# Rebalancing of the causal depthwise-convolution taps between the Tensor, Vector and GpSimd engines

A Trainium2 kernel in raw Bass, reviewed for correctness before it was run.

## The reference

~~~python
import math
import jax, jax.numpy as jnp
from jax import lax
import numpy as np
D_MODEL = 1024
BATCH = 1
SEQ = 512
DEPTH = 1
CHUNK = 64
D_MIX = D_MODEL
D_SSM = D_MIX // 2
SSM_GROUP = 16
N_SSM_GROUPS = D_SSM // SSM_GROUP
SSM_STATE = 64
D_CONV = D_MIX - D_SSM
CONV_WIDTH = 31
D_IN_PROJ = D_SSM + 2 * D_CONV
PEER_HEADS = 8
PEER_KEYS = 128
PEER_EXPERTS = PEER_KEYS * PEER_KEYS
PEER_TOPK = 16
PEER_DKEY = 256
PEER_HALF = PEER_DKEY // 2
PEER_BLOCK = 128
EPS = 1e-6
DT_MIN = 0.001
DT_MAX = 0.1
kernel_name = "hybrid_s5_conformer_peer_block"
def rmsnorm(x, g):
    xf = x.astype(jnp.float32)
    out = xf * lax.rsqrt(jnp.mean(xf * xf, axis=-1, keepdims=True) + EPS) * g.astype(jnp.float32)
    return out.astype(x.dtype)
def s5_mixer(u, lam_re, lam_im, log_dt, b_re, b_im, c_re, c_im, d_skip, glu_w, glu_b):
    bsz, seq, _ = u.shape
    f32 = jnp.float32
    ug = u.astype(f32).reshape(bsz, seq, N_SSM_GROUPS, SSM_GROUP)
    lr = lam_re.astype(f32)
    li = lam_im.astype(f32)
    dt = jnp.exp(log_dt.astype(f32))[:, None]
    mag = jnp.exp(lr * dt)
    ang = li * dt
    lb_re = mag * jnp.cos(ang)
    lb_im = mag * jnp.sin(ang)
    num_re = lb_re - 1.0
    num_im = lb_im
    den = lr * lr + li * li
    f_re = (num_re * lr + num_im * li) / den
    f_im = (num_im * lr - num_re * li) / den
    br = b_re.astype(f32)
    bi = b_im.astype(f32)
    bb_re = f_re[..., None] * br - f_im[..., None] * bi
    bb_im = f_re[..., None] * bi + f_im[..., None] * br
    bu_re = jnp.einsum('blgh,gph->blgp', ug, bb_re)
    bu_im = jnp.einsum('blgh,gph->blgp', ug, bb_im)
    a_re = jnp.broadcast_to(lb_re[None, None], (1, seq, N_SSM_GROUPS, SSM_STATE))
    a_im = jnp.broadcast_to(lb_im[None, None], (1, seq, N_SSM_GROUPS, SSM_STATE))
    def combine(e1, e2):
        a1r, a1i, b1r, b1i = e1
        a2r, a2i, b2r, b2i = e2
        return (a1r * a2r - a1i * a2i,
                a1r * a2i + a1i * a2r,
                a2r * b1r - a2i * b1i + b2r,
                a2r * b1i + a2i * b1r + b2i)
    _, _, s_re, s_im = lax.associative_scan(combine, (a_re, a_im, bu_re, bu_im), axis=1)
    y = (jnp.einsum('blgp,ghp->blgh', s_re, c_re.astype(f32))
         - jnp.einsum('blgp,ghp->blgh', s_im, c_im.astype(f32))
         + d_skip.astype(f32).reshape(N_SSM_GROUPS, SSM_GROUP) * ug)
    y = jax.nn.gelu(y, approximate=False)
    gate = jnp.einsum('blgh,ghk->blgk', y, glu_w.astype(f32)) + glu_b.astype(f32).reshape(N_SSM_GROUPS, SSM_GROUP)
    y = y * jax.nn.sigmoid(gate)
    return y.reshape(bsz, seq, D_SSM).astype(u.dtype)
def conformer_conv(v, g, conv_w, conv_b, ln_g, ln_b):
    h = v * jax.nn.sigmoid(g)
    h = lax.conv_general_dilated(
        h, conv_w[:, None, :], window_strides=(1,), padding=[(CONV_WIDTH - 1, 0)],
        dimension_numbers=('NWC', 'WIO', 'NWC'), feature_group_count=D_CONV) + conv_b
    hf = h.astype(jnp.float32)
    mu = jnp.mean(hf, axis=-1, keepdims=True)
    var = jnp.mean(jnp.square(hf - mu), axis=-1, keepdims=True)
    hn = (hf - mu) * lax.rsqrt(var + EPS) * ln_g.astype(jnp.float32) + ln_b.astype(jnp.float32)
    return jax.nn.silu(hn).astype(v.dtype)
def peer_ffn(xn, w_q, sub_k1, sub_k2, u_tab, v_tab):
    bsz, seq, d = xn.shape
    xt = xn.reshape(-1, PEER_BLOCK, d)
    k1 = sub_k1.astype(jnp.float32)
    k2 = sub_k2.astype(jnp.float32)
    def block(xb):
        q = (xb @ w_q).astype(jnp.float32).reshape(PEER_BLOCK, PEER_HEADS, 2, PEER_HALF)
        s1 = jnp.einsum('thk,nk->thn', q[:, :, 0], k1)
        s2 = jnp.einsum('thk,nk->thn', q[:, :, 1], k2)
        v1, i1 = lax.top_k(s1, PEER_TOPK)
        v2, i2 = lax.top_k(s2, PEER_TOPK)
        cand = (v1[..., :, None] + v2[..., None, :]).reshape(PEER_BLOCK, PEER_HEADS, PEER_TOPK * PEER_TOPK)
        sc, ci = lax.top_k(cand, PEER_TOPK)
        e1 = jnp.take_along_axis(i1, ci // PEER_TOPK, axis=-1)
        e2 = jnp.take_along_axis(i2, ci % PEER_TOPK, axis=-1)
        eid = e1 * PEER_KEYS + e2
        gates = jax.nn.softmax(sc, axis=-1)
        u_sel = u_tab[eid]
        act = jax.nn.gelu(jnp.einsum('td,thkd->thk', xb, u_sel).astype(jnp.float32), approximate=False)
        w = (gates * act).astype(xb.dtype)
        return jnp.einsum('thk,thkd->td', w, v_tab[eid])
    out = lax.map(block, xt)
    return out.reshape(bsz, seq, d)
def setup_inputs(seed: int = 0) -> dict:
    key = jax.random.key(seed)
    ks = jax.random.split(key, 24)
    f32 = jnp.float32
    nrm = lambda k, shape, s: (jax.random.normal(k, shape, f32) * s).astype(f32)
    L_, G, P, H = DEPTH, N_SSM_GROUPS, SSM_STATE, SSM_GROUP
    x = jax.random.normal(ks[0], (BATCH, SEQ, D_MODEL), f32)
    norm1_g = 1.0 + nrm(ks[1], (L_, D_MODEL), 0.02)
    w_in = nrm(ks[2], (L_, D_MODEL, D_IN_PROJ), D_MODEL ** -0.5)
    lam_re = -0.5 + nrm(ks[3], (L_, G, P), 0.01)
    lam_im = math.pi * jnp.arange(P, dtype=f32)[None, None, :] + nrm(ks[4], (L_, G, P), 0.01)
    log_dt = jax.random.uniform(ks[5], (L_, G), f32, math.log(DT_MIN), math.log(DT_MAX))
    ssm_b_re = nrm(ks[6], (L_, G, P, H), (2.0 * H) ** -0.5)
    ssm_b_im = nrm(ks[7], (L_, G, P, H), (2.0 * H) ** -0.5)
    ssm_c_re = nrm(ks[8], (L_, G, H, P), (2.0 * P) ** -0.5)
    ssm_c_im = nrm(ks[9], (L_, G, H, P), (2.0 * P) ** -0.5)
    ssm_d = nrm(ks[10], (L_, D_SSM), 1.0)
    glu_w = nrm(ks[11], (L_, G, H, H), H ** -0.5)
    glu_b = nrm(ks[12], (L_, D_SSM), 0.02)
    conv_w = nrm(ks[13], (L_, CONV_WIDTH, D_CONV), CONV_WIDTH ** -0.5)
    conv_b = nrm(ks[14], (L_, D_CONV), 0.02)
    conv_ln_g = 1.0 + nrm(ks[15], (L_, D_CONV), 0.02)
    conv_ln_b = nrm(ks[16], (L_, D_CONV), 0.02)
    w_out = nrm(ks[17], (L_, D_MIX, D_MODEL), D_MIX ** -0.5)
    norm2_g = 1.0 + nrm(ks[18], (L_, D_MODEL), 0.02)
    peer_wq = nrm(ks[19], (L_, D_MODEL, PEER_HEADS * PEER_DKEY), D_MODEL ** -0.5)
    peer_k1 = nrm(ks[20], (L_, PEER_KEYS, PEER_HALF), PEER_HALF ** -0.5)
    peer_k2 = nrm(ks[21], (L_, PEER_KEYS, PEER_HALF), PEER_HALF ** -0.5)
    peer_u = nrm(ks[22], (L_, PEER_EXPERTS, D_MODEL), D_MODEL ** -0.5)
    kv, kf = jax.random.split(ks[23])
    peer_v = nrm(kv, (L_, PEER_EXPERTS, D_MODEL), 0.5)
    final_g = 1.0 + nrm(kf, (D_MODEL,), 0.02)
    return {"x": x, "norm1_g": norm1_g, "w_in": w_in, "lam_re": lam_re, "lam_im": lam_im,
            "log_dt": log_dt, "ssm_b_re": ssm_b_re, "ssm_b_im": ssm_b_im, "ssm_c_re": ssm_c_re,
            "ssm_c_im": ssm_c_im, "ssm_d": ssm_d, "glu_w": glu_w, "glu_b": glu_b,
            "conv_w": conv_w, "conv_b": conv_b, "conv_ln_g": conv_ln_g, "conv_ln_b": conv_ln_b,
            "w_out": w_out, "norm2_g": norm2_g, "peer_wq": peer_wq, "peer_k1": peer_k1,
            "peer_k2": peer_k2, "peer_u": peer_u, "peer_v": peer_v, "final_g": final_g}
def reference(x, norm1_g, w_in, lam_re, lam_im, log_dt, ssm_b_re, ssm_b_im, ssm_c_re, ssm_c_im,
              ssm_d, glu_w, glu_b, conv_w, conv_b, conv_ln_g, conv_ln_b, w_out, norm2_g,
              peer_wq, peer_k1, peer_k2, peer_u, peer_v, final_g):
    for l in range(DEPTH):
        h = rmsnorm(x, norm1_g[l])
        z = h @ w_in[l]
        u_ssm = z[..., :D_SSM]
        v_conv = z[..., D_SSM:D_SSM + D_CONV]
        g_conv = z[..., D_SSM + D_CONV:]
        y_ssm = s5_mixer(u_ssm, lam_re[l], lam_im[l], log_dt[l], ssm_b_re[l], ssm_b_im[l],
                         ssm_c_re[l], ssm_c_im[l], ssm_d[l], glu_w[l], glu_b[l])
        y_conv = conformer_conv(v_conv, g_conv, conv_w[l], conv_b[l], conv_ln_g[l], conv_ln_b[l])
        x = x + jnp.concatenate([y_ssm, y_conv], axis=-1) @ w_out[l]
        x = x + peer_ffn(rmsnorm(x, norm2_g[l]), peer_wq[l], peer_k1[l], peer_k2[l], peer_u[l], peer_v[l])
    return rmsnorm(x, final_g)
_drawn_inputs = setup_inputs
def setup_inputs(seed=0):
    import zlib
    import numpy as np
    out = dict(_drawn_inputs(seed))
    spreads = {}
    factors = {'lam_re': 200.0,
     'glu_b': 5.871,
     'final_g': 21.493,
     'lam_im': 16.087,
     'log_dt': 15.995,
     'ssm_b_re': 22.163,
     'ssm_b_im': 21.469,
     'ssm_c_re': 22.646,
     'ssm_c_im': 24.207}
    for name, (base, spread) in spreads.items():
        noise = np.random.default_rng([zlib.crc32(name.encode()), seed]).standard_normal(out[name].shape)
        drawn = base * np.exp(spread * noise) if base else spread * noise
        out[name] = __import__('jax').numpy.asarray(drawn.astype(out[name].dtype))
    for name, factor in factors.items():
        out[name] = (out[name] * factor).astype(out[name].dtype)
    return out
~~~

## The kernel before

This version passed the check below.

Parts that the change does not touch are left out, as marked.

~~~python
from contextlib import ExitStack
import numpy as np
import concourse.bass as bass
from concourse import mybir
F32 = mybir.dt.float32
F32R = mybir.dt.float32r
F16 = mybir.dt.float16
U32 = mybir.dt.uint32
ALU = mybir.AluOpType
ACT = mybir.ActivationFunctionType
AX_X = mybir.AxisListType.X
P = 128
D = 1024
T = 512
NC = D // P
GROUPS, CH, STATE = 32, 16, 64
PAIRS = GROUPS // 2
SUB = P // CH
NSUB = T // SUB
CT = 4
GPT = GROUPS // CT
WIDTH = 31
DCT = 3
PE_TAP = 15
GP_TAP = 13
PAD = WIDTH - 1
HEADS, KEYS, TOPK = 8, 128, 16
TB = T // P
EPS = 1e-6
WIN, WOUT, WQ = 0, 12, 20
UT = WQ + 2 * HEADS
VT = UT + KEYS
NTILES = VT + KEYS
ALONE = 32
STEP_TOK = 8
SPREAD = T // STEP_TOK
GROUP = 4
GCH = 64
PIECES = 4
OH = 4
GSCALE = 16384.0
GP_OUT = (1, 4, 7)
ZERO_AT = 16
Y_OUT_AT = (27, 29)
SCAN_AT = 13
EXP_AT = 18
V_G1, V_G2, V_GF, V_CB, V_LG, V_LB, V_D, V_GB, V_CW = 0, 8, 16, 24, 28, 32, 36, 40, 44
NV = V_CW + CT * WIDTH
S_LR, S_LI, S_DT, S_BR, S_BI, S_CR, S_CI = 0, 16, 32, 48, 304, 560, 816
NS = 1072
NEG = -3.0e38
TWO_PI = (6.28125, 0.0019350051879882812, 3.019916050e-07)
MAGIC = 12582912.0
PI_IN = 3.1415925
def wait(eng, sem, value):
    if not (isinstance(value, int) and value <= 0):
        eng.wait_ge(sem, value)
class Chain:
    def __init__(self, eng, sem):
        self.eng, self.sem, self.n = eng, sem, 0
    def step(self, ins):
        ins.then_inc(self.sem, 1)
        self.n += 1
        self.eng.wait_ge(self.sem, self.n)
def build(nc, vecs, ssm, xT, glu_bd, keys, tiles, outT):
    with ExitStack() as ctx:
        def sb(name, shape, dt=F32, c=ctx):
            return c.enter_context(nc.sbuf_tensor(name, shape, dt))
        def sem(name):
            return ctx.enter_context(nc.semaphore(name))
        vec = sb("vec", [P, NV])
        ones = sb("ones", [P, P])
        ident = sb("ident", [P, P])
        iota_row = sb("iota_row", [P, P])
        iota16 = sb("iota16", [P, TOPK])
        epsc = sb("epsc", [P, 1])
        gelu_warm = sb("gelu_warm", [P, 1])
        rstd = sb("rstd", [P, T])
        x2 = sb("x2", [P, NC, T])
        rhs_hi = sb("rhs_hi", [P, NC, T], F32R)
        rhs_lo = sb("rhs_lo", [P, NC, T], F32R)
        raw = sb("raw", [P, 2, D])
        w_hi = sb("w_hi", [P, 2, D], F32R)
        w_lo = sb("w_lo", [P, 2, D], F32R)
        keyT = sb("keyT", [P, 2, KEYS])
        PS = ctx.enter_context(nc.psum_tensor("PS", [P, 8, T], F32))
        u_scr = nc.dram_tensor("u_scr", [SUB, CH, GROUPS, NSUB], F32).ap()
        y_scr = nc.dram_tensor("y_scr", [2, SUB, CH, GROUPS // 2, NSUB], F32).ap()
        act_scr = nc.dram_tensor("act_scr", [KEYS, P, T], F32).ap()
        gate_scr = nc.dram_tensor("gate_scr", [P, T // GCH, KEYS * GCH], F32).ap()
        pre = ExitStack()
        prm = sb("prm", [P, NS], F32, pre)
        bd = sb("bd", [P, CT, P], F32, pre)
        xuc = sb("xuc", [P, NC, T], F32, pre)
        hc = sb("hc", [P, CT, PAD + T], F32, pre)
        sg = sb("sg", [P, 2, T], F32, pre)
        names = ("kk", "exps", "phi", "turns", "red", "half", "mag", "sin", "sinh", "cos", "pr", "pi",
                 "fpr", "fpi", "nfpr", "nfpi", "t9")
        tab = {n: sb("tab_" + n, [P, PAIRS, SUB + 1], F32, pre) for n in names}
        rev_r = sb("rev_r", [P, PAIRS, SUB], F32, pre)
        rev_i = sb("rev_i", [P, PAIRS, SUB], F32, pre)
        small = sb("small", [P, 12, PAIRS], F32, pre)
        cp_r = sb("cp_r", [P, PAIRS, SUB + 1, CH], F32, pre)
        cp_i = sb("cp_i", [P, PAIRS, SUB + 1, CH], F32, pre)
        m1 = sb("m1", [P, 2, PAIRS, P], F32, pre)
        rot_r = sb("rot_r", [P, PAIRS, NSUB + 1], F32, pre)
        rot_i = sb("rot_i", [P, PAIRS, NSUB + 1], F32, pre)
        big = sb("big", [P, 8192], F32, pre)
        prod = sb("prod", [P, 2, T], F32, pre)
        pre.close()
        u_t = xuc[:, 0:CT, :]
        cv = xuc[:, CT:NC, :]
        gp_taps = [(DCT, k) for k in range(PE_TAP)] + [(DCT - 1, k) for k in range(GP_TAP, WIDTH)]
        gp_sum = {DCT: cv[:, DCT, :], DCT - 1: sg[:, 0, :]}
        m2 = x2[:].rearrange("p c t -> p (c t)").rearrange("p (g m) -> p g m", g=GROUPS)
        tmp = big[:, 0:PAIRS * (SUB + 1) * CH]
        kimp = big[:, 0:4096].rearrange("p (g m) -> p g m", g=GROUPS)
        za, zb, zc, zt = (big[:, i * 1024:(i + 1) * 1024] for i in range(4))
        ysb = big[:, 0:2048]
        Y_BANKS = (2, 3, 6, 7)
        sq = big[:, 4096:8192].rearrange("p (c t) -> p c t", c=NC)
        ab_r = big[:, 4096:6144].rearrange("p (a j h) -> p a j h", a=PAIRS, j=SUB)
        ab_i = big[:, 6144:8192].rearrange("p (a j h) -> p a j h", a=PAIRS, j=SUB)
        u_sub = big[:, 4096:6144].rearrange("p (g c) -> p g c", g=GROUPS)
        diag = big[:, 6144:8192].rearrange("p (k c) -> p k c", c=P)
        states_r, states_i = m1[:, 0], m1[:, 1]
        y_t = big[:, 4096:6144].rearrange("p (a t) -> p a t", a=CT)
        peer = ExitStack()
        act_sb = sb("act_sb", [P, 2, T], F32, peer)
        q_sb = sb("q_sb", [P, 2, T], F32, peer)
        oh_1 = sb("oh_1", [P, OH, GROUP, KEYS], F16, peer)
        oh_gh = sb("oh_gh", [P, OH, GROUP, KEYS], F16, peer)
        oh_gl = sb("oh_gl", [P, OH, GROUP, KEYS], F16, peer)
        iota_h = sb("iota_h", [P, KEYS], F16, peer)
        e1T = sb("e1T", [P, P], F32, peer)
        e2T = sb("e2T", [P, P], F32, peer)
        gT = sb("gT", [P, P], F32, peer)
        ghT = sb("ghT", [P, P], F16, peer)
        ghTf = sb("ghTf", [P, P], F32, peer)
        glT = sb("glT", [P, P], F32, peer)
        topv = sb("topv", [P, 2, TB, TOPK], F32, peer)
        topi = sb("topi", [P, 2, TB, TOPK], U32, peer)
        selv = sb("selv", [P, TB, TOPK], F32, peer)
        seli = sb("seli", [P, TB, TOPK], U32, peer)
        sel_all = sb("sel_all", [P, TB, HEADS, TOPK], F32, peer)
        ci_all = sb("ci_all", [P, TB, HEADS, TOPK], U32, peer)
        i1_all = sb("i1_all", [P, TB, HEADS, TOPK], F32, peer)
        i2_all = sb("i2_all", [P, TB, HEADS, TOPK], F32, peer)
        pos = sb("pos", [P, TB, P], U32, peer)
        pos_a = sb("pos_a", [P, TB, P], F32, peer)
        pos_b = sb("pos_b", [P, TB, P], F32, peer)
        e1 = sb("e1", [P, TB, P], F32, peer)
        e2 = sb("e2", [P, TB, P], F32, peer)
        sel_now = sb("sel_now", [P, 3, P], F32, peer)
        gsum = sb("gsum", [P, 2, TB * HEADS], F32, peer)
        route = ExitStack()
        s_all = sb("s_all", [P, 2 * HEADS, T], F32, route)
        s_cur = sb("s_cur", [P, 2, TB, KEYS], F32, route)
        s_cut = sb("s_cut", [P, 2, TB, KEYS], F32, route)
        cand = sb("cand", [P, TB, TOPK * TOPK], F32, route)
        cand_cut = sb("cand_cut", [P, TB, TOPK * TOPK], F32, route)
        eq = sb("eq", [P, P * TOPK], F32, route)
        route.close()
        gst = sb("gst", [P, 2, KEYS, GCH], F32, peer)
        peer.close()
        late = ExitStack()
        fsq = sb("fsq", [P, NC, T], F32, late)
        wt = sb("wt", [P, 2, T], F32, late)
        wt_hi = sb("wt_hi", [P, 2, T], F32R, late)
        wt_lo = sb("wt_lo", [P, 2, T], F32R, late)
        g_in = sb("g_in", [P, 2, T // GCH, 2, GCH], F32, late)
        a_in = sb("a_in", [P, 2, 2, T], F32, late)
        xg = sb("xg", [P, 3, T], F32, late)
        late.close()
        vec_in, prm_in, bd_in, key_in, x_again = map(sem, (
            "vec_in", "prm_in", "bd_in", "key_in", "x_again"))
        x_in = [sem(f"x_in{c}") for c in range(NC // 2)]
        raw_full = [sem(f"raw_full{s}") for s in range(2)]
        hi_done = [sem(f"hi_done{s}") for s in range(2)]
        lo_done = [sem(f"lo_done{s}") for s in range(2)]
        mm_done = [sem(f"mm_done{s}") for s in range(2)]
        evacuated = [sem(f"evacuated{s}") for s in range(2)]
        act_stored = [sem(f"act_stored{s}") for s in range(2)]
        const_ok, iota_ok = sem("const_ok"), sem("iota_ok")
        dve_chain, act_chain = sem("dve_chain"), sem("act_chain")
        sq_done, ms_done, std_done, rhs_hi_done, rhs_done = map(sem, (
            "sq_done", "ms_done", "std_done", "rhs_hi_done", "rhs_done"))
        dt_done, angle_done, trig_done, tab_done, ab_done, cp_done = map(sem, (
            "dt_done", "angle_done", "trig_done", "tab_done", "ab_done", "cp_done"))
        m1_part, m1_out, k_part, k_out, m2_zero, m2_in = map(sem, (
            "m1_part", "m1_out", "k_part", "k_out", "m2_zero", "m2_in"))
        u_stored, u_in, z_done, z_read, sp_done, m2_used, y_done, y_out = map(sem, (
            "u_stored", "u_in", "z_done", "z_read", "sp_done", "m2_used", "y_done", "y_out"))
        y_stored = [sem(f"y_stored{h}") for h in range(2)]
        y_in = [sem(f"y_in{h}") for h in range(2)]
        ypre_done, gelu_done, glu_done, gsig_done, yssm_done = map(sem, (
            "ypre_done", "gelu_done", "glu_done", "gsig_done", "yssm_done"))
        tap_done = [sem(f"tap_done{a}") for a in range(DCT)]
        h_ready, pool_chain, sig_done, prod_done, prod_used, cv3_done = map(sem, (
            "h_ready", "pool_chain", "sig_done", "prod_done", "prod_used", "cv3_done"))
        mean_done, xc_done, csq_done, var_done, cstd_done, hn_done, silu_done = map(
            sem, ("mean_done", "xc_done", "csq_done", "var_done",
                  "cstd_done", "hn_done", "silu_done"))
        half_done, x2_done, states_zero = sem("half_done"), sem("x2_done"), sem("states_zero")
        diag_done, pe_taps = sem("diag_done"), sem("pe_taps")
        pair_done, scaled, rstd_done, out_gp = map(sem, ("pair_done", "scaled", "rstd_done", "out_gp"))
        sum_done, sum2_done, xn_odd = sem("sum_done"), sem("sum2_done"), sem("xn_odd")
        sq2_done, ms2_done, std2_done, xn_done, xhi_done, xn_ready = map(sem, (
            "sq2_done", "ms2_done", "std2_done", "xn_done", "xhi_done", "xn_ready"))
        s_done, s_out, top_done, key_done, sub_done, exp_done, sel_done, selT_done, selT_out, wt_part = map(sem, (
            "s_done", "s_out", "top_done", "key_done", "sub_done", "exp_done", "sel_done", "selT_done", "selT_out",
            "wt_part"))
        oh_done = [sem(f"oh_done{s}") for s in range(OH)]
        g_mm = [sem(f"g_mm{s}") for s in range(OH)]
        g_out = [sem(f"g_out{s}") for s in range(OH)]
        g_stored = [sem(f"g_stored{s}") for s in range(2)]
        ga_in = [sem(f"ga_in{s}") for s in range(2)]
        wt_done = [sem(f"wt_done{s}") for s in range(2)]
        peer_done, fin_done, fsq_done, fms_done, fstd_done, out_ready, out_stored = map(sem, (
            "peer_done", "fin_done", "fsq_done", "fms_done", "fstd_done", "out_ready", "out_stored"))
        block = ctx.enter_context(nc.Block())
        TURN_TILES = SPREAD // TB
        TILE_GROUPS = STEP_TOK // GROUP
        SLOT_USES = P // GROUP // OH
        R_WOUT, R_WQ, R_U, R_V = WOUT // 2, WQ // 2, UT // 2, VT // 2
        R_SPREAD = R_U + ALONE // 2
        R_REST = R_SPREAD + SPREAD // 2
# ... lines 228 to 442 left out
        def _(act):
# ... lines 444 to 478 left out
            act.wait_ge(m1_part, 8)
            for k in range(PE_TAP, WIDTH):
                w0 = V_CW + DCT * WIDTH + k
                act.activation(diag[:, k - PE_TAP, :], ident[:], ACT.Copy, scale=vec[:, w0:w0 + 1]
                               ).then_inc(diag_done, 1)
            n_ring = 0
# ... lines 485 to 612 left out
        def _(pe):
# ... lines 614 to 683 left out
            pe.wait_ge(h_ready, 1)
            pe.wait_ge(diag_done, WIDTH - PE_TAP)
            for k in range(PE_TAP, WIDTH):
                mm = pe.matmul(PS[:, 1, :], diag[:, k - PE_TAP, :], hc[:, DCT, k:k + T], start=(k == PE_TAP),
                               stop=(k == WIDTH - 1))
            mm.then_inc(pe_taps, 1)
            pe.wait_ge(cv3_done, 1)
            for n, a in enumerate((DCT, 0, 1, 2)):
                if a < DCT:
                    pe.wait_ge(tap_done[a], WIDTH if a < DCT - 1 else GP_TAP + 1)
                mm = pe.matmul(PS[:, 0, :], ones[:], cv[:, a, :], start=(n == 0), stop=(n == CT - 1))
            mm.then_inc(mean_done, 1)
# ... lines 696 to 805 left out
        def _(dve):
# ... lines 807 to 923 left out
            TAPS_A_TILE = 4
# ... lines 925 to 988 left out
            state_parts(states_i, zc, zb, ALU.add)
            if SCAN_AT < GP_TAP:
                taps(SCAN_AT, GP_TAP, (1, 2))
            taps(GP_TAP, WIDTH, (1,))
            dve.wait_ge(prod_used, PE_TAP - 1)
            dve.wait_ge(pe_taps, 1)
            stt(cv[:, DCT, :], PS[:, 1, :], vec[:, V_CB + DCT:V_CB + DCT + 1], cv[:, DCT, :], ALU.add, ALU.add
                ).then_inc(cv3_done, 1)
            dve.wait_ge(prod_used, len(gp_taps) - 2)
            dve.wait_ge(tap_done[DCT - 1], GP_TAP)
            tt(cv[:, DCT - 1, :], cv[:, DCT - 1, :], sg[:, 0, :], ALU.add).then_inc(tap_done[DCT - 1], 1)
            for a in range(CT):
# ... lines 1001 to 1054 left out
            STAGES = 11
# ... lines 1056 to 1171 left out
def kernel(**inputs):
# ... lines 1173 to 1205 left out
    for name, arr in (("vecs", vecs), ("ssm", ssm), ("xT", xT), ("glu_bd", glu_bd), ("keys", keys),
                      ("tiles", tiles)):
        arrays[name] = np.ascontiguousarray(arr)
        args.append(nc.dram_tensor(name, arrays[name].shape, F32, kind="ExternalInput").ap())
    outT = nc.dram_tensor("outT", (P, NC, T), F32, kind="ExternalOutput").ap()
# ... lines 1211 to 1215 left out
~~~

## The change

The 31-tap depthwise convolution is divided by channel tile and tap index among three engines. PE applies the late taps of channel tile 3 through diagonal matrices. The product ring feeding GpSimd covers the early taps of tile 3 and the late taps of tile 2, and DVE does the rest. Raising `PE_TAP` to 17 shortens the diagonal chain from 16 matmuls to 14, and lowering `GP_TAP` to 12 gives the ring one more tap of tile 2. The ring grows from 33 taps to 36, and the waits derived from these constants follow the new split.

~~~diff
--- before.py
+++ after.py
@@ -20,10 +20,10 @@
 CT = 4
 GPT = GROUPS // CT
 WIDTH = 31
 DCT = 3
-PE_TAP = 15
-GP_TAP = 13
+PE_TAP = 17
+GP_TAP = 12
 PAD = WIDTH - 1
 HEADS, KEYS, TOPK = 8, 128, 16
 TB = T // P
 EPS = 1e-6
~~~

## The check

The check is the build for the chip, then a run in the instruction-level simulator with its race detector on. The run must end, and the outputs must be finite and agree with the reference within bounds. The ways it can end:

A. it passes
B. a data race: two accesses to the same memory (SBUF, PSUM or DRAM) that nothing orders, a PSUM bank conflict among them
C. a semaphore race: a wait that different increments can meet, or an increment or clear that is not ordered with a wait and can change what the wait sees
D. deadlock or hang: instructions wait on each other for ever, whether the build finds the cycle, the simulator stops, or the run times out
E. NaN or inf turns up in an output or on the way
F. wrong values: finite, but they differ from the reference by more than the check allows
G. a read of memory that was never written or still holds another tile's data, or an access out of bounds
H. the build refuses the kernel: no space, an operand or instruction that the hardware rules do not allow, or a check of the builder such as low-precision accumulation
I. the chip stops the program with an error

## The review, before the run

**Diagonal taps (ACT, PE).** `diag` is `big[:, 6144:8192]`, which is 16 slots of 128 columns. The loop `range(PE_TAP, WIDTH)` now writes slots 0 to 13. ACT gives 14 increments of `diag_done` and PE waits for `WIDTH - PE_TAP` = 14. The start and stop flags follow `k == PE_TAP` and `k == WIDTH - 1`, so the group in bank 1 is well formed. `act.wait_ge(m1_part, 8)` still guards the reuse of `ab_i`'s bytes. Safe.

**Tile 3 coverage.** The ring covers taps 0..16 and PE covers 17..30, which is 31 with no overlap. DVE merges them after `prod_used >= PE_TAP - 1` = 16 and `pe_taps >= 1`. Safe, provided the first tap of each ring sum bypasses `prod`. The old numbers (14 for 15 taps, 31 for 33) fit that.

**Product ring.** `gp_taps` has 17 + 19 = 36 entries, so 34 pass through `prod`. The last wait is `len(gp_taps) - 2` = 34. `Y_OUT_AT`, if it indexes this ring, still lies within it. `ZERO_AT` = 16, on the same reading, is neither first tap (indices 0 and 17). No cycle of waits is visible.

**Tiles 1 and 2 on DVE.** This place deserves the least trust. `SCAN_AT` stays 13 while `GP_TAP` falls to 12. The code after the scan is:

`if SCAN_AT < GP_TAP: taps(SCAN_AT, GP_TAP, (1, 2))`
`taps(GP_TAP, WIDTH, (1,))`

The first line resumes tiles 1 and 2 at `SCAN_AT`, so the code before the scan must already have done taps 0..12 on both. Previously 13 == 13 and the two pieces met exactly. Now the guard is false, but nothing shown cuts the earlier part back to 12. A clamp such as `min(SCAN_AT, GP_TAP)` would have to be in the omitted lines. Those lines are described as untouched by the change, so they probably use `SCAN_AT` alone.

Without a clamp the counts are as follows.

- Tile 1: taps 0..12, then 12..30, make 32 increments of `tap_done[1]`, with tap 12 applied twice. PE waits for `WIDTH` = 31, which is met before DVE's last update of `cv[:, 1, :]` completes.
- Tile 2: DVE does taps 0..12, which is 13 increments, while the ring also does tap 12. The merge is the 14th increment. PE waits for `GP_TAP + 1` = 13, which DVE's ordinary taps meet before the merge.

For tile 2, PE's other order comes from `pe.wait_ge(cv3_done, 1)`. DVE signals `cv3_done` before it waits for `prod_used` 34 and issues `tt(cv[:, DCT - 1, :], cv[:, DCT - 1, :], sg[:, 0, :], ALU.add)`. PE can therefore read `cv[:, 2, :]` for the mean while DVE still has to write it, and nothing orders that pair.

DVE's own wait before the merge, `tap_done[DCT - 1] >= GP_TAP`, is also one short. If `taps` waits for count `k` before tap `k`, each tile 1 tap after the repeated one would start without waiting for its predecessor. The Trainium skill's "VectorE: DVE Perf Modes" page says in-order issue does not make such a same-engine read-after-write safe.

The doubled tap would also give wrong convolution values. The race detector should object during the run, before outputs are compared.

**Semaphore kind.** On the shown lines `tap_done` is raised by DVE alone, in program order. The fault is a threshold one too low, leaving memory unordered, rather than competing increments. Nothing starves, because every affected count is too high.

**Other.** No shape, dtype or allocation changes. Moving a tap between fp32 engines only reorders sums. `hc` is padded for every `k`, and no new uninitialised read appears.

Chances: A 0.14, B 0.70, C 0.03, D 0.04, E 0.01, F 0.06, G 0.01, H 0.01, I 0.00.

Forecast: B

## The result

The version failed with a data race.

~~~text
RaceCondition: Single-core race (core 0)
READ(xuc) without proper synchronization with prior op WRITE(xuc) which is DVE instruction #213, but this READ is only synchronized with DVE instructions through #210.
Prior Instruction I-4385 : DVE TensorScalarPtr out=[dt.float32@xuc_set+2560:[[4096, 128], [1, 512]]] in=[dt.float32@hc_set:R[DVE_tmp_4390][[2168, 128], [1, 512]], dt.float32@vec_set:R[DVE_tmp_4396][[168, 128], [1, 1]], dt.float32@xuc_set+2560:[[4096, 128], [1, 512]]] op0=AluOpType.mult reverse0=False op1=AluOpType.add reverse1=False apply_transpose=False is_tensor_scalar_addr=False is_scalar_tensor_tensor=True is_tensor_tensor_scan=False negate_second_output=False  update:S[tap_done1]++1
Current Instruction I-4385 : DVE TensorScalarPtr out=[dt.float32@xuc_set+2560:[[4096, 128], [1, 512]]] in=[dt.float32@hc_set:R[DVE_tmp_4390][[2168, 128], [1, 512]], dt.float32@vec_set:R[DVE_tmp_4396][[168, 128], [1, 1]], dt.float32@xuc_set+2560:[[4096, 128], [1, 512]]] op0=AluOpType.mult reverse0=False op1=AluOpType.add reverse1=False apply_transpose=False is_tensor_scalar_addr=False is_scalar_tensor_tensor=True is_tensor_tensor_scan=False negate_second_output=False  update:S[tap_done1]++1
~~~

## The repair

A later version passed the same check. Against the failing version:

~~~diff
--- before.py
+++ after.py
@@ -15,38 +15,38 @@
 NC = D // P
 GROUPS, CH, STATE = 32, 16, 64
 PAIRS = GROUPS // 2
 SUB = P // CH
 NSUB = T // SUB
 CT = 4
 GPT = GROUPS // CT
 WIDTH = 31
 DCT = 3
-PE_TAP = 17
-GP_TAP = 12
+PE_TAP = 19
+GP_TAP = 13
 PAD = WIDTH - 1
 HEADS, KEYS, TOPK = 8, 128, 16
 TB = T // P
 EPS = 1e-6
 WIN, WOUT, WQ = 0, 12, 20
 UT = WQ + 2 * HEADS
 VT = UT + KEYS
 NTILES = VT + KEYS
 ALONE = 32
 STEP_TOK = 8
 SPREAD = T // STEP_TOK
 GROUP = 4
 GCH = 64
 PIECES = 4
 OH = 4
 GSCALE = 16384.0
 GP_OUT = (1, 4, 7)
-ZERO_AT = 16
+ZERO_AT = 14
 Y_OUT_AT = (27, 29)
 SCAN_AT = 13
 EXP_AT = 18
 V_G1, V_G2, V_GF, V_CB, V_LG, V_LB, V_D, V_GB, V_CW = 0, 8, 16, 24, 28, 32, 36, 40, 44
 NV = V_CW + CT * WIDTH
 S_LR, S_LI, S_DT, S_BR, S_BI, S_CR, S_CI = 0, 16, 32, 48, 304, 560, 816
 NS = 1072
 NEG = -3.0e38
 TWO_PI = (6.28125, 0.0019350051879882812, 3.019916050e-07)
~~~

## Which parts matter

Each of these was run through the same check:

- only the part of the repair at lines 24 to 25 (from `PE_TAP = 17`) of the failing version: passed the check
- only the part of the repair at lines 43 to 43 (from `ZERO_AT = 16`) of the failing version: failed with a data race, as before

## Why

**The fault.** The change sets `GP_TAP = 12` and leaves `SCAN_AT = 13`. After the scan the DVE code reads:

`if SCAN_AT < GP_TAP: taps(SCAN_AT, GP_TAP, (1, 2))`
`taps(GP_TAP, WIDTH, (1,))`

The first line resumes tiles 1 and 2 at `SCAN_AT`, so earlier, left-out code must stop at tap 12 when `SCAN_AT` is 13. In the passing version both constants were 13 and the two pieces met. Now the guard is false and the second line starts tile 1 again at tap 12. The inference is that the earlier piece does not clamp to `GP_TAP`; the failure fits this.

**Reading the message.** `xuc` has 4096 elements per row and 512 per chunk, so `xuc_set+2560` is chunk 5. `cv` is `xuc[:, CT:NC, :]` with `CT = 4`, so this is `cv[:, 1, :]`, tile 1. The update `S[tap_done1]++1` agrees. The chunk is both the output and the last input, so each tap is a read-modify-write of its accumulator. Prior and current are the same instruction, I-4385, and its `hc` and `vec` operands take their offsets from registers. It is one loop body meeting its own earlier trip.

**The arithmetic.** Assume tap k waits for `tap_done[1]` to reach k; the body of `taps` is left out.

- Taps 0 to 12 before the scan bring the count to 13.
- The repeated tap 12 waits for 12, which is already met, and is the 14th increment.
- Tap 13 waits for 13, which the first tap 12 has already supplied. Its read of the accumulator is not ordered after the repeated tap 12's write.
- Every later tap is short by one in the same way. Tile 1 ends at 13 + 19 = 32 increments, not 31.

This matches a read synchronised only with an older DVE instruction than the last writer. The numbers #210 and #213 are not tied to particular taps here, because the loop's instruction count is not shown.

Two further consequences follow from the same overlap; the run stopped before showing either. Tap 12 of tile 1 would be added twice. Tap 12 of tile 2 would be done by both DVE and the ring, and PE's `GP_TAP + 1` = 13 could be met before the merge with `sg[:, 0, :]`.

**The repair.** The part with `PE_TAP = 19` and `GP_TAP = 13` passed alone; `ZERO_AT = 14` alone failed as before. Changing `ZERO_AT` is therefore neither needed nor enough to remove this race.

Within the part that passed, `GP_TAP = 13` is what matters by the code. It equals `SCAN_AT` again, so tile 1 gets each tap once and its count agrees with the tap number. `PE_TAP` splits only tile 3, while the racing bytes and semaphore belong to tile 1. The two values were not separated by a run: `GP_TAP = 13` with `PE_TAP = 17` is not run.

This is a cure and not a silencing, since it removes the repeated tap itself and adds no wait to hide it. It does not remove the dependence, however: on this reading the code still needs `GP_TAP` to be at least `SCAN_AT`, and nothing shown checks that. Lowering `SCAN_AT` to 12, or clamping the earlier piece to `min(SCAN_AT, GP_TAP)`, is not run.

**Not settled.** The left-out lines before the scan and the body of `taps` are inferred. Which of the several unordered pairs would have shown without the first is unknown.

## On a chip

It would probably do harm, because the repeated tap 12, inferred from the code, would make the convolution wrong even without a stale read. Whether the reported read itself would be stale is less certain. The Trainium skill's "VectorE: DVE Perf Modes" page measured stale data on trn2 between consecutive DVE ops with no semaphore, for a `[P,1]` statistic and for the tail of a tile just written, and one intervening DVE op removed the effect. Here each tap reads all 512 columns of its accumulator from the first one, a shape the page does not report, and the full loop body is not shown.

## The review in hindsight

The review named the cause and the letter. The deciding step was "`SCAN_AT` stays 13 while `GP_TAP` falls to 12", followed by the count of 32 increments on tile 1. Its sentence that "each tile 1 tap after the repeated one would start without waiting for its predecessor" fits the pair the tool reported.

Its emphasis was elsewhere. It developed the PE read of `cv[:, 2, :]` against the merge at more length and put the DVE chain on tile 1 after it. DVE reaches the tile 1 taps before the merge in code order, so that chain was the likelier first report.

The tile 2 argument also has a gap. It says "PE's other order comes from `pe.wait_ge(cv3_done, 1)`" and that nothing else orders the pair, but PE's loop takes `a` in the order `(DCT, 0, 1, 2)` and waits on `tap_done[0]` and `tap_done[1]` first. Tile 1's taps are issued before the merge, so that wait does not help. Where tile 0's taps are issued is not shown, and the review did not consider it.

## What to carry to other kernels

When a tuning constant moves, look for other constants that held the same value and check every place where one range ends at the first and another begins at the second. An `if A < B` guard that skips a middle piece covers one direction only; work out what the following range does when A exceeds B.

Where a wait threshold is the loop index, a repeated trip leaves the semaphore count ahead, and later waits on that semaphore whose thresholds still follow the index can be met too early. An in-place accumulation on the Vector engine still needs a wait with the right count or an explicit drain, because in-order issue does not by itself make its read-after-write safe.
